# A change to a kernel

A Trainium2 kernel in Tile for eight cores. Each change is traced through the code before it is run; then its result is given, and at the end why.

## The inputs

From the reference program:

~~~python
D_MODEL = 1024
BATCH = 1
SEQ = 512
DEPTH = 2
DA_HEADS = 4
DA_QK_DIM = 64
DA_V_DIM = 2 * DA_QK_DIM
DA_WIDTH = DA_HEADS * DA_V_DIM
Q_BLOCK = 128
HG_HEADS = 4
HG_K = 128
HG_V = 128
HG_KW = HG_HEADS * HG_K
HG_WIDTH = HG_HEADS * HG_V
HG_CHUNK = 64
SG_GROUPS = 8
SG_CHUNK = 128
SG_WIDTH = D_MODEL
SG_GROUP_DIM = SG_WIDTH // SG_GROUPS
REL_BUCKETS = 32
REL_MAX_DIST = 128
D_FF = -(-8 * D_MODEL // (3 * 256)) * 256
N_EVEN = (DEPTH + 1) // 2
N_ODD = DEPTH // 2
EVEN_SPLITS = (DA_WIDTH, DA_WIDTH, DA_WIDTH, HG_KW, HG_KW, HG_KW, HG_WIDTH, HG_WIDTH)
EVEN_IN = sum(EVEN_SPLITS)
ODD_IN = 2 * SG_WIDTH
EPS = 1e-6
kernel_name = 'hybrid_diffattn_hgrn2_sgu_encoder'
_drawn_inputs = setup_float32
def setup_float32(seed: int = 0) -> dict:
    key = jax.random.key(0)
    ks = jax.random.split(key, 22)
    def nrm(k, shape, scale):
        return jax.random.normal(k, shape, jnp.float32) * scale
    return {
        'x': nrm(ks[0], (BATCH, SEQ, D_MODEL), 1.0),
        'rel_bias': nrm(ks[1], (REL_BUCKETS, DA_HEADS), 0.5),
        'norm_mix': 1.0 + nrm(ks[2], (DEPTH, D_MODEL), 0.02),
        'norm_ffn': 1.0 + nrm(ks[3], (DEPTH, D_MODEL), 0.02),
        'norm_final': 1.0 + nrm(ks[4], (D_MODEL,), 0.02),
        'w_in_even': nrm(ks[5], (N_EVEN, D_MODEL, EVEN_IN), D_MODEL ** -0.5),
        'w_out_even': nrm(ks[6], (N_EVEN, DA_WIDTH + HG_WIDTH, D_MODEL), (DA_WIDTH + HG_WIDTH) ** -0.5),
        'lambda_q1': nrm(ks[7], (N_EVEN, DA_QK_DIM), 0.1),
        'lambda_k1': nrm(ks[8], (N_EVEN, DA_QK_DIM), 0.1),
        'lambda_q2': nrm(ks[9], (N_EVEN, DA_QK_DIM), 0.1),
        'lambda_k2': nrm(ks[10], (N_EVEN, DA_QK_DIM), 0.1),
        'da_subln': 1.0 + nrm(ks[11], (N_EVEN, DA_V_DIM), 0.02),
        'hg_lb_fwd': nrm(ks[12], (N_EVEN, HG_KW), 0.1),
        'hg_lb_bwd': nrm(ks[13], (N_EVEN, HG_KW), 0.1),
        'hg_norm': 1.0 + nrm(ks[14], (N_EVEN, HG_V), 0.02),
        'w_in_odd': nrm(ks[15], (N_ODD, D_MODEL, ODD_IN), D_MODEL ** -0.5),
        'sg_norm': 1.0 + nrm(ks[16], (N_ODD, SG_WIDTH), 0.02),
        'sg_w': nrm(ks[17], (N_ODD, SG_GROUPS, SG_CHUNK, SG_CHUNK), SG_CHUNK ** -0.5),
        'sg_b': 1.0 + nrm(ks[18], (N_ODD, SG_GROUPS, SG_CHUNK), 0.1),
        'w_out_odd': nrm(ks[19], (N_ODD, SG_WIDTH, D_MODEL), SG_WIDTH ** -0.5),
        'w_ffn_in': nrm(ks[20], (DEPTH, D_MODEL, 2 * D_FF), D_MODEL ** -0.5),
        'w_ffn_out': nrm(ks[21], (DEPTH, D_FF, D_MODEL), D_FF ** -0.5),
    }
def setup_float32(seed=0):
    import zlib
    import numpy as np
    out = dict(_drawn_inputs(seed))
    spreads = {}
    factors = {'norm_ffn': 3.325,
     'norm_final': 23.544,
     'lambda_q2': 6.661,
     'lambda_k2': 8.0,
     'da_subln': 4.415,
     'hg_norm': 6.483,
     'sg_norm': 106.75,
     'lambda_q1': 64.0,
     'lambda_k1': 64.0,
     'sg_b': 21.487}
    for name, (base, spread) in spreads.items():
        noise = np.random.default_rng([zlib.crc32(name.encode()), seed]).standard_normal(out[name].shape)
        drawn = base * np.exp(spread * noise) if base else spread * noise
        out[name] = __import__('jax').numpy.asarray(drawn.astype(out[name].dtype))
    for name, factor in factors.items():
        out[name] = (out[name] * factor).astype(out[name].dtype)
    return out
def setup_inputs():
    return {k: jnp.asarray(v).astype(jnp.bfloat16) for k, v in setup_float32(0).items()}
~~~

## The kernel

This version passes the check below.

~~~python
import contextlib
import numpy as np
import ml_dtypes
import concourse.bass as bass
from concourse import mybir
ALL = ("core_a", "core_b", "hbm")
BF = mybir.dt.bfloat16
F32 = mybir.dt.float32
ACT = mybir.ActivationFunctionType
OP = mybir.AluOpType
AX = mybir.AxisListType
G = [list(range(8))]
EPS = 1e-6
LEVELS = [64, 32, 16, 8, 4, 2, 1]
NL = 9 * 128
def input_shard_spec():
    return {
        "rel_bias": (None, ("core_a", "core_b")),
        "sg_w": (None, ALL, None, None),
        "sg_b": (None, ALL, None),
        "sg_norm": (None, ALL),
    }
def _bucket(rel):
    n = abs(rel)
    base = 16 if rel > 0 else 0
    if n < 8:
        return base + n
    for i, t in enumerate((12, 16, 23, 32, 46, 64, 91)):
        if n < t:
            return base + 8 + i
    return base + 15
def _scan_matrices():
    M = np.zeros((128, NL), np.float32)
    for li, B in enumerate(LEVELS):
        for t in range(128):
            mid = (t // (2 * B)) * 2 * B + B
            if t >= mid:
                M[mid:t + 1, li * 128 + t] = 1
            else:
                M[t + 1:mid, li * 128 + t] = 1
    for t in range(128):
        M[:t + 1, 7 * 128 + t] = 1
        M[t + 1:, 8 * 128 + t] = 1
    return M
def _block_masks():
    m = np.zeros((128, 5, 32), np.float32)
    for li, B in enumerate((8, 4, 2, 1)):
        for j in range(128):
            for i in range(32):
                jj = j % 32
                if jj // (2 * B) == i // (2 * B) and (jj // B) % 2 == 0 and (i // B) % 2 == 1:
                    m[j, li, i] = 1
    for j in range(128):
        m[j, 4, j % 32] = 1
    return m
CW = NL + 160 + 768
SW = 128 + 128 + 64
def _constants():
    M = _scan_matrices()
    Mr = M.copy()
    for b in range(9):
        Mr[:, b * 128:(b + 1) * 128] = M[::-1, b * 128:(b + 1) * 128][:, ::-1]
    K = _block_masks()
    Kr = K[::-1, :, ::-1]
    cb = np.zeros((8, 128, CW), np.float32)
    for c in range(8):
        cb[c, :, 0:NL] = M if c % 2 == 0 else Mr
        cb[c, :, NL:NL + 160] = (K if c % 2 == 0 else Kr).reshape(128, 160)
        for li, B in enumerate((64, 32, 16)):
            first = ((np.arange(128) // B) % 2 == 0).astype(np.float32)
            kf = first if c % 2 == 0 else 1 - first
            o = NL + 160 + li * 128
            cb[c, :, o:o + 128] = kf
            cb[c, :, o + 384:o + 512] = 1 - kf
    cs = np.zeros((128, SW), np.float32)
    cs[:, 0:128] = np.eye(128)
    cs[:, 128:256] = np.eye(128)[::-1]
    for b in range(4):
        for p in range(16):
            cs[16 * b + p, 256 + 16 * (3 - b) + p] = 1
            cs[64 + 16 * b + p, 256 + 16 * (3 - b) + p] = 1
    cf = np.zeros((8, 128, 258), np.float32)
    for c in range(8):
        for i in range(128):
            cf[c, i, i % 64] = 1
        cf[c, :, 128:256] = 1
        cf[c, :, 64:128] = cf[c, :, 0:64]
        cf[c, :, 256] = 1 - c % 2
        cf[c, :, 257] = c % 2
    oh = np.zeros((32, 2 * 1280), np.float32)
    for c in range(2):
        for d in range(5):
            for m in range(255):
                blk = 128 * (d - 1) * (1 if c % 2 == 0 else -1)
                oh[_bucket(blk + m - 127), c * 1280 + d * 256 + m] = 1
    bf = ml_dtypes.bfloat16
    return cb.astype(bf), cs.astype(bf), cf, oh.astype(bf)
def kernel(tc, ins, outs):
    nc = tc.nc
    PE, DVE, AC, POOL, SP = nc.tensor, nc.vector, nc.scalar, nc.gpsimd, nc.sync
    out = outs[0][0]
    cb_d, cs_d, cf_d, oh_d = (nc.inline_tensor(a, name=n) for a, n in zip(_constants(), ("k_cb", "k_cs", "k_cf", "k_oh")))
    pid = SP.partition_id()
    par = pid % 2
    head = pid // 2
    x = ins["x"][0]
    with contextlib.ExitStack() as st:
        sb = st.enter_context(tc.sbuf_pool(name="sb", bufs=1))
        wk = st.enter_context(tc.sbuf_pool(name="wk", bufs=2))
        bg = st.enter_context(tc.sbuf_pool(name="bg", bufs=4))
        pools = [tc.psum_pool(name="ps", bufs=5), tc.psum_pool(name="pp", bufs=3)]
        pools = [(p, p.__enter__()) for p in pools]
        ps, psd = pools[0][1], pools[1][1]
        def bank(name, dt=F32):
            return ps.tile([128, 512 if dt == F32 else 1024], dt, name=name, tag="ps")
        def bank2(name, dt=F32):
            return psd.tile([128, 512 if dt == F32 else 1024], dt, name=name, tag="pd")
        tc.keep_in_program_order(AC.preload_act_table_set("natural_log_exp_and_others"))
        cs = sb.tile([128, SW], BF, name="cs")
        AC.dma_start(out=cs[:], in_=cs_d[:, :])
        nrow0 = sb.tile([8, 128], BF, name="nrow0")
        POOL.dma_start(out=nrow0[:], in_=ins["norm_mix"][0].rearrange("(k p) -> k p", p=128))
        nrow = sb.tile([35, 128], BF, name="nrow")
        POOL.dma_start(out=nrow[0:16, :], in_=ins["norm_mix"][:, :].rearrange("l (k p) -> (l k) p", p=128))
        oh = sb.tile([32, 1280], BF, name="oh")
        rb = sb.tile([32, 1], BF, name="rb")
        POOL.dma_start(out=rb[:], in_=ins["rel_bias"][:, :])
        POOL.dma_start(out=nrow[16:32, :], in_=ins["norm_ffn"][:, :].rearrange("l (k p) -> (l k) p", p=128))
        POOL.dma_start(out=nrow[32:33, :], in_=ins["hg_norm"][:, :])
        POOL.dma_start(out=nrow[33:34, :], in_=ins["da_subln"][:, :])
        POOL.dma_start(out=nrow[34:35, :], in_=ins["sg_norm"][:, :])
        lamt = sb.tile([128, 4, 64], BF, name="lamt")
        for i, n in enumerate(("lambda_q1", "lambda_k1", "lambda_q2", "lambda_k2")):
            POOL.dma_start(out=lamt[:, i, :], in_=ins[n][0].partition_broadcast(128))
        xt = []
        xr = x.rearrange("(b p) d -> b p d", p=128)
        for a in range(4):
            t = [par * 3, par + 1, 2 - par, 3 - par * 3][a]
            xa = bg.tile([128, 2, 1024], BF, name=f"x{a}", tag="ev") if a % 2 == 0 else xa
            SP.dma_start(out=xa[:, a % 2], in_=xr[bass.ds(t, 1)].squeeze(0))
            xt.append(xa[:, a % 2])
        W = ins["w_in_even"][0].rearrange("(k p) n -> p k n", p=128)
        win = sb.tile([128, 8, 896], BF, name="win", tag="win")
        wtok, wch = win[:, :, 0:384], win[:, :, 384:896]
        def load_w(dst, off):
            SP.dma_start(out=dst, in_=W[:, :, bass.ds(off, 128)])
        cb = sb.tile([128, CW], BF, name="cb")
        cf = sb.tile([128, 258], F32, name="cf")
        load_w(wtok[:, :, 0:128], 2048 + par * 512 + head * 128)
        load_w(wch[:, :, 0:128], 1536 + head * 128)
        SP.dma_start(out=cb[:], in_=cb_d[bass.ds(pid, 1)].squeeze(0))
        load_w(wtok[:, :, 128:256], 3072 + head * 128)
        SP.dma_start(out=oh[:], in_=oh_d[:, bass.ds(par * 1280, 1280)])
        SP.dma_start(out=cf[:], in_=cf_d[bass.ds(pid, 1)].squeeze(0))
        load_w(wch[:, :, 128:256], 512 + head * 128)
        load_w(wch[:, :, 256:384], 0 + head * 128)
        load_w(wtok[:, :, 256:384], 1024 + head * 128)
        load_w(wch[:, :, 384:512], 3584 + head * 128)
        wfi = [None, None]
        def load_wfi(l, gate=None, part=(0, 2)):
            if wfi[l] is None:
                wfi[l] = sb.tile([128, 8, 704], BF, name=f"wfi{l}", tag=("wfi", "win")[l])
            w = wfi[l]
            Wf = ins["w_ffn_in"][l].rearrange("(k p) n -> p k n", p=128)
            for h in range(*part):
                if gate is not None:
                    tc.keep_in_program_order(POOL.tensor_copy(w[0:1, 0, 352 * h:352 * h + 1], gate))
                SP.dma_start(out=w[:, :, 352 * h:352 * h + 352], in_=Wf[:, :, bass.ds(pid * 352 + 2816 * h, 352)])
        wfo = [[None] * 3, [None] * 3]
        def load_wfo(l, c, gate=None, part=(0, 4)):
            m = 96 if c == 2 else 128
            if wfo[l][c] is None:
                wfo[l][c] = sb.tile([128, 8, 1024], BF, name=f"wfo{l}{c}", tag=f"wfo{c}")
            w = wfo[l][c]
            Wo = ins["w_ffn_out"][l].rearrange("(r f) n -> f r n", r=8)
            for q in range(*part):
                if gate is not None:
                    tc.keep_in_program_order(POOL.tensor_copy(w[0:1, 2 * q, 0:1], gate))
                SP.dma_start(out=w[0:m, 2 * q:2 * q + 2], in_=Wo[c * 128:c * 128 + m, 2 * q:2 * q + 2])
        MT = cb[:, 0:NL]
        masks = cb[:, NL:NL + 160].rearrange("p (l i) -> p l i", i=32)
        I, J = cs[:, 0:128], cs[:, 128:256]
        half_k = cb[:, NL + 160:NL + 544].rearrange("p (l i) -> p l i", l=3)
        half_q = cb[:, NL + 544:NL + 928].rearrange("p (l i) -> p l i", l=3)
        P64, P64b = cs[0:64, 256:320], cs[64:128, 256:320]
        fold, foldp, onesf = cf[:, 0:64], cf[:, 0:128], cf[:, 128:256]
        m0, m1 = cf[:, 256:257], cf[:, 257:258]
        nhalf = sb.tile([128, 64], F32, name="nhalf")
        DVE.memset(nhalf[:], -0.5)
        neg1 = sb.tile([128, 1], F32, name="neg1")
        DVE.memset(neg1[:], -1.0)
        ones128 = sb.tile([128, 128], BF, name="ones128")
        DVE.memset(ones128[:], 1.0)
        onesb = ones128[:, 0:1]
        one1 = sb.tile([1, 128], BF, name="one1")
        DVE.memset(one1[:], 1.0)
        def warm(n, r=1):
            w = bank("warm")
            rhs = ones128[:].unsqueeze(1).broadcast_to([128, r, 128])
            for i in range(n):
                tc.keep_in_program_order(PE.matmul(w[:, 0:128 * r].rearrange("p (r t) -> p r t", r=r), lhsT=ones128[:], rhs=rhs, start=True, stop=True))
        def rstd_of(ms, name, eps=True):
            w = ms.shape[-1]
            r = sb.tile([ms.shape[0], w], F32, name=name)
            if eps:
                POOL.tensor_scalar(r[:], ms, EPS, None, OP.add)
                ms = r[:]
            POOL.tensor_tensor(r[:], ms, nhalf[0:ms.shape[0], 0:w], OP.pow)
            return r
        epst = sb.tile([128, 1], F32, name="epst")
        DVE.memset(epst[:], EPS)
        def rstd_act(ms, out_, tmp):
            AC.activation(tmp, ms, ACT.Ln, bias=epst[0:ms.shape[0]])
            AC.activation(out_, tmp, ACT.Exp, scale=-0.5)
        def sig(dst, src, n, name, tag=None):
            e = wk.tile([128, n], BF, name=name + "e", tag="sge")
            AC.activation(e[:], src, ACT.Exp, scale=-1.0)
            DVE.tensor_scalar(e[:], e[:], 2.0 ** 63, None, OP.min)
            l = wk.tile([128, n], F32, name=name + "l", tag="sgl")
            AC.activation(l[:], e[:], ACT.Ln, bias=1.0)
            AC.activation(dst, l[:], ACT.Exp, scale=-1.0)
        warm(50)
        gT0 = sb.tile([128, 8], F32, name="gT0")
        pt = bank("pg0", BF)
        PE.transpose(pt[:, 0:8], nrow0[:], I[0:8, 0:8])
        DVE.tensor_copy(gT0[:], pt[:, 0:8])
        hnT = sb.tile([128, 8, 512], BF, name="hnT", tag="hn")
        ssx = sb.tile([128, 4], F32, name="ssx")
        for a in range(4):
            junk = wk.tile([128, 1024], BF, name="junk", tag="junk")
            if a % 2 == 0:
                AC.activation(junk[:], xt[a], ACT.Square, scale=1.0 / 32, accum_out=ssx[:, a:a + 1])
            else:
                DVE.scalar_tensor_tensor(junk[:], xt[a], 1.0 / 1024, xt[a], OP.mult, OP.mult, accum_out=ssx[:, a:a + 1])
            r = sb.tile([128, 2], F32, name=f"rx{a}")
            rstd_act(ssx[:, a:a + 1], r[:, 0:1], r[:, 1:2])
            dr = wk.tile([128, 128], BF, name="dr", tag="vn")
            AC.activation(dr[:], I, ACT.Copy, scale=r[:, 0:1])
            T = slice(a * 128, (a + 1) * 128)
            for h in range(2):
                tp = bank("tp")
                for k in range(4):
                    PE.matmul(tp[:, k * 128:(k + 1) * 128], lhsT=xt[a][:, h * 512 + k * 128:h * 512 + (k + 1) * 128], rhs=dr[:], start=True, stop=True)
                if h == 0:
                    DVE.tensor_tensor(hnT[:, 0:4, T], tp[:].rearrange("p (k t) -> p k t", k=4), gT0[:, 0:4].unsqueeze(2).broadcast_to([128, 4, 128]), OP.mult)
                else:
                    DVE.tensor_tensor(hnT[:, 4:6, T], tp[:, 0:256].rearrange("p (k t) -> p k t", k=2), gT0[:, 4:6].unsqueeze(2).broadcast_to([128, 2, 128]), OP.mult)
                    for k in range(2, 4):
                        AC.activation(hnT[:, 4 + k, T], tp[:, k * 128:(k + 1) * 128], ACT.Copy, scale=gT0[:, 4 + k:5 + k])
        kk = sb.tile([128, 4, 128], BF, name="kk")
        itok = sb.tile([128, 4, 128], BF, name="itok", tag="s6")
        vtok = sb.tile([128, 4, 128], BF, name="vtok", tag="s7")
        payA = sb.tile([128, 8, 4, 16], BF, name="payA")
        payB = sb.tile([128, 8, 4, 16], BF, name="payB")
        pz = bank("pz")
        for a in range(4):
            z = pz[:, a * 128:(a + 1) * 128]
            for k in range(8):
                PE.matmul(z, lhsT=hnT[:, k, a * 128:(a + 1) * 128], rhs=wtok[:, k, 0:128], start=k == 0, stop=k == 7)
        def chan(lo, n, name):
            p = bank(name)
            for k in range(8):
                PE.matmul(p[:, 0:n], lhsT=wch[:, k, lo:lo + 128], rhs=hnT[:, k, 0:n], start=k == 0, stop=k == 7)
            return p
        def tok(lo, tiles, name):
            p = bank(name)
            for a in range(tiles):
                for k in range(8):
                    PE.matmul(p[:, a * 128:(a + 1) * 128], lhsT=hnT[:, k, a * 128:(a + 1) * 128], rhs=wtok[:, k, lo:lo + 128], start=k == 0, stop=k == 7)
            return p
        pq = chan(0, 512, "pq")
        ez = sb.tile([128, 512], BF, name="ez")
        lT = sb.tile([128, 4, 128], BF, name="lT", tag="s5")
        for u in range(2):
            U = slice(256 * u, 256 * u + 256)
            AC.activation(ez[:, U], pz[:, U], ACT.Exp, scale=-1.0)
            DVE.tensor_scalar(ez[:, U], ez[:, U], 2.0 ** 63, None, OP.min)
            AC.activation(lT[:, 2 * u:2 * u + 2, :], ez[:, U].rearrange("p (a i) -> p a i", a=2), ACT.Ln, bias=1.0)
        gT = sb.tile([128, 35], F32, name="gT")
        pt = bank("pg", BF)
        PE.transpose(pt[:, 0:35], nrow[:], I[0:35, 0:35])
        DVE.tensor_copy(gT[:], pt[:, 0:35])
        gmix1, gffn = gT[:, 8:16], [gT[:, 16:24], gT[:, 24:32]]
        hgc = gT[:, 32:33]
        subc = sb.tile([128, 1], F32, name="subc")
        DVE.tensor_scalar(subc[:], gT[:, 33:34], 0.8, None, OP.mult)
        bd = nc.dram_tensor("bd_scr", [1408], BF)
        brow = sb.tile([1, 1408], BF, name="brow", tag="wfo2")
        POOL.memset(brow[:, 1280:1408], 0.0)
        for lo, hi in ((0, 512), (512, 1024), (1024, 1280)):
            pb = bank("pb")
            PE.matmul(pb[0:1, 0:hi - lo], lhsT=rb[:], rhs=oh[:, lo:hi], start=True, stop=True)
            DVE.tensor_copy(brow[:, lo:hi], pb[0:1, 0:hi - lo])
        SP.dma_start(out=bd[:], in_=brow[0])
        hank = sb.tile([128, 5, 128], BF, name="hank")
        bap = bd[:]
        hank_src = bass.AP(bap.tensor, bap.offset, [[1, 128], [256, 5], [1, 128]])
        SP.dma_start(out=hank[:], in_=hank_src)
        xown = sb.tile([128, 512], BF, name="xown")
        xo = x.rearrange("(b r p) (h f) -> r h b p f", b=4, p=16, h=2)
        for h in range(2):
            SP.dma_start(out=xown[64 * h:64 * h + 64, :], in_=xo[bass.ds(pid, 1)].squeeze(0)[h])
        woe = sb.tile([128, 8, 1024], BF, name="woe", tag="wo")
        for q in range(2):
            SP.dma_start(out=woe[:, 4 * q:4 * q + 4], in_=ins["w_out_even"][0].rearrange("(k p) n -> p k n", p=128)[:, 4 * q:4 * q + 4])
        load_wfi(0)
        wuv = sb.tile([128, 8, 256], BF, name="wuv")
        Wd = ins["w_in_odd"][0].rearrange("(k p) n -> p k n", p=128)
        load_wfo(0, 0)
        r4 = lambda t: t[:].rearrange("p (a i) -> p a i", a=4)
        qT = sb.tile([128, 512], BF, name="qT", tag="s0")
        dk = sb.tile([128, 512], BF, name="dk", tag="s1")
        dq = sb.tile([128, 256], BF, name="dq")
        E = sb.tile([128, 9, 4, 128], BF, name="E", tag="wfo1")
        def decays(c):
            for a in range(4):
                pd = bank2("pd")
                PE.matmul(pd[:, 0:384], lhsT=lT[:, a, :], rhs=MT[:, c * 384:(c + 1) * 384], start=True, stop=True)
                AC.activation(E[:, 3 * c:3 * c + 3, a, :], pd[:, 0:384].rearrange("p (l i) -> p l i", l=3), ACT.Exp, scale=-1.0)
        lz = wk.tile([128, 512], F32, name="lz", tag="sgl")
        AC.activation(lz[:], ez[:], ACT.Ln, bias=1.0)
        fz = wk.tile([128, 512], BF, name="fz", tag="sge")
        AC.activation(fz[:], lz[:], ACT.Exp, scale=-1.0)
        decays(0)
        DVE.tensor_tensor(kk[:].rearrange("p a i -> p (a i)"), ez[:], fz[:], OP.mult)
        kT = sb.tile([128, 512], BF, name="kT", tag="s2")
        tk = bank("tk", BF)
        for a in range(4):
            PE.transpose(tk[:, a * 128:(a + 1) * 128], kk[:, a, :], I)
        DVE.tensor_copy(kT[:], tk[:, 0:512])
        decays(1)
        sq = wk.tile([128, 512], BF, name="sq", tag="act")
        sig(sq[:], pq[:], 512, "sq")
        DVE.tensor_tensor(qT[:], sq[:], pq[:], OP.mult)
        pi = tok(128, 4, "pi")
        pk = chan(128, 512, "pk")
        decays(2)
        pq2 = chan(256, 256, "pq2")
        AC.activation(dk[:], pk[:], ACT.Copy)
        AC.activation(dq[:], pq2[:, 0:256], ACT.Copy, scale=0.125)
        AC.activation(itok[:], r4(pi), ACT.Copy)
        smaj = lambda ap: ap.rearrange("p (b R t) -> p b R t", b=2, R=8)
        km = sb.tile([128, 3, 512], BF, name="km")
        qm = sb.tile([128, 3, 512], BF, name="qm")
        for m_, t_, h_ in ((km, kT, half_k), (qm, qT, half_q)):
            for l in (2, 0, 1):
                (POOL if l == 2 else DVE).tensor_tensor(m_[:, l].rearrange("p (a i) -> p a i", a=4), r4(t_), h_[:, l, :].unsqueeze(1).broadcast_to([128, 4, 128]), OP.mult)
        Kx = sb.tile([128, 8, 512], BF, name="Kx", tag="wfo2")
        Qx = sb.tile([128, 8, 512], BF, name="Qx")
        Ef = E[:].rearrange("p l a i -> p l (a i)")
        DVE.tensor_tensor(Kx[:, 0:3], Ef[:, 0:3], km[:], OP.mult)
        bc = lambda t, n: t[:].unsqueeze(1).broadcast_to([128, n, 512])
        DVE.tensor_tensor(Kx[:, 3:6], Ef[:, 3:6], bc(kT, 3), OP.mult)
        DVE.tensor_tensor(Qx[:, 0:3], Ef[:, 0:3], qm[:], OP.mult)
        DVE.tensor_tensor(Qx[:, 3:6], Ef[:, 3:6], bc(qT, 3), OP.mult)
        DVE.tensor_tensor(Kx[:, 6], Ef[:, 6], kT[:], OP.mult)
        POOL.tensor_tensor(Kx[:, 7], Ef[:, 8], kT[:], OP.mult)
        DVE.tensor_tensor(Qx[:, 6], Ef[:, 6], qT[:], OP.mult)
        POOL.tensor_tensor(Qx[:, 7], Ef[:, 7], qT[:], OP.mult)
        xk = lambda l, a: Kx[:, l, a * 128:(a + 1) * 128]
        xq = lambda l, a: Qx[:, l, a * 128:(a + 1) * 128]
        T32 = sb.tile([128, 4], F32, name="T32")
        DVE.tensor_scalar(T32[:], E[:, 7, :, 127], m0, None, OP.mult)
        DVE.scalar_tensor_tensor(T32[:], E[:, 7, :, 0], m1, T32[:], OP.mult, OP.add)
        QX = sb.tile([128, 3, 128], BF, name="QX")
        DVE.tensor_scalar(QX[:, 0, :], xq(7, 2), T32[:, 1:2], None, OP.mult)
        DVE.tensor_scalar(QX[:, 2, :], xq(7, 3), T32[:, 2:3], None, OP.mult)
        DVE.tensor_scalar(QX[:, 1, :], QX[:, 2, :], T32[:, 1:2], None, OP.mult)
        attT = sb.tile([128, 4, 128], BF, name="attT")
        pat = bank2("pat")
        for a in range(4):
            PE.matmul(pat[:, a * 128:(a + 1) * 128], lhsT=xk(0, a), rhs=xq(0, a), start=a == 0, stop=False, skip_group_check=True)
        for l, B in ((1, 64), (2, 32)):
            for a in range(4):
                for q in range(128 // B):
                    s2 = slice(B * q, B * q + B)
                    c2 = slice(a * 128 + B * q, a * 128 + B * q + B)
                    PE.matmul(pat[s2, c2], lhsT=Kx[:, l, c2], rhs=Qx[:, l, c2], start=False, stop=False, skip_group_check=True)
        ess = []
        for qa in range(2):
            es, rs = [], []
            ess.append((es, rs))
            for s in range(2):
                pss = bank("pss")
                P = slice(64 * s, 64 * s + 64)
                PE.matmul(pss[:], lhsT=dq[P, qa * 128:(qa + 1) * 128], rhs=dk[P, :], start=True, stop=False)
                PE.matmul(pss[:], lhsT=J, rhs=hank[:, 1 - qa:5 - qa, :], start=False, stop=True)
                nm = sb.tile([128, 1], F32, name=f"nm{qa}{s}")
                DVE.tensor_reduce(nm[:], pss[:], AX.X, OP.max, negate=True)
                e = wk.tile([128, 512], BF, name=f"e{s}", tag=("hi", "lo")[s])
                sm = sb.tile([128, 1], F32, name=f"sm{qa}{s}")
                AC.activation(e[:], pss[:], ACT.Exp, bias=nm[:], accum_out=sm[:])
                r = sb.tile([128, 1], F32, name=f"r{qa}{s}")
                DVE.reciprocal(r[:], sm[:])
                es.append(e)
                rs.append(r)
        attc = sb.tile([128, 6, 128], BF, name="attc")
        PAIRS = [(0, 1), (0, 2), (0, 3), (1, 2), (1, 3), (2, 3)]
        rhsq = {(0, 1): xq(7, 1), (0, 2): QX[:, 0, :], (0, 3): QX[:, 1, :], (1, 2): xq(7, 2), (1, 3): QX[:, 2, :], (2, 3): xq(7, 3)}
        msk = sb.tile([128, 5, 4, 32], BF, name="msk")
        for l0, l1 in ((4, 5), (0, 4)):
            pm = bank("pm")
            n = l1 - l0
            vm = pm[:, 0:n * 128].rearrange("p (l a i) -> p l a i", l=n, a=4)
            for lv in range(l0, l1):
                for a in range(4):
                    for q in range(4):
                        s1 = slice(a * 128 + 32 * q, a * 128 + 32 * q + 32)
                        s2 = slice(32 * q, 32 * q + 32)
                        L, R = (kT[:, s1], qT[:, s1]) if lv == 4 else (Kx[:, 3 + lv, s1], Qx[:, 3 + lv, s1])
                        PE.matmul(vm[s2, lv - l0, a, :], lhsT=L, rhs=R, start=True, stop=True)
            DVE.tensor_tensor(msk[:, l0:l1], vm, masks[:, l0:l1, :].unsqueeze(2).broadcast_to([128, n, 4, 32]), OP.mult)
        for half in range(2):
            pc = bank("pc")
            for i in range(3):
                pr = PAIRS[half * 3 + i]
                PE.matmul(pc[:, i * 128:(i + 1) * 128], lhsT=xk(7, pr[0]), rhs=rhsq[pr], start=True, stop=True)
            AC.activation(attc[:, half * 3:half * 3 + 3, :], pc[:, 0:384].rearrange("p (c i) -> p c i", i=128), ACT.Copy)
        pv_ = tok(256, 4, "pv_")
        AC.activation(vtok[:], r4(pv_), ACT.Copy)
        pg_ = chan(384, 256, "pg_")
        sg = wk.tile([128, 256], BF, name="sg", tag="xc")
        sig(sg[:], pg_[:, 0:256], 256, "sg")
        DVE.tensor_tensor(payA[:, :, 2:4, :].rearrange("p R b t -> p b R t"), smaj(pg_[:, 0:256]), smaj(sg[:]), OP.mult)
        warm(8)
        le = sb.tile([128, 2, 64], F32, name="le")
        POOL.tensor_tensor(le[:, 0], lamt[:, 0], lamt[:, 1], OP.mult)
        POOL.tensor_tensor(le[:, 1], lamt[:, 2], lamt[:, 3], OP.mult)
        ls = sb.tile([128, 2], F32, name="ls")
        DVE.tensor_reduce(ls[:], le[:], AX.X, OP.add)
        lx = sb.tile([128, 2], F32, name="lx")
        AC.activation(lx[:], ls[:], ACT.Exp)
        nlam = sb.tile([128, 1], F32, name="nlam")
        DVE.scalar_tensor_tensor(nlam[:], lx[:, 1:2], -0.2, lx[:, 0:1], OP.add, OP.subtract)
        pTs = []
        for qa in range(2):
            es, rs = ess[qa]
            c2 = sb.tile([128, 1], F32, name=f"c2{qa}")
            DVE.tensor_tensor(c2[:], rs[1][:], nlam[:], OP.mult)
            dg = wk.tile([128, 2, 128], BF, name="dg", tag="vn")
            DVE.tensor_scalar(dg[:, 0], I, rs[0][:], None, OP.mult)
            DVE.tensor_scalar(dg[:, 1], I, c2[:], None, OP.mult)
            tp = bank("tpp")
            for k in range(4):
                for s_ in range(2):
                    PE.matmul(tp[:, k * 128:(k + 1) * 128], lhsT=es[s_][:, k * 128:(k + 1) * 128], rhs=dg[:, s_], start=s_ == 0, stop=s_ == 1)
            pT = wk.tile([128, 4, 128], BF, name="pT", tag="pT")
            pTs.append(pT)
            for h in range(2):
                H = slice(2 * h, 2 * h + 2)
                src = tp[:].rearrange("p (k q) -> p k q", k=4)[:, H]
                if h == 0:
                    DVE.tensor_copy(pT[:, H], src)
                else:
                    AC.activation(pT[:, H], src, ACT.Copy)
        pa4 = pat[:].rearrange("p (a i) -> p a i", a=4)
        for l in (4, 0, 1, 2, 3):
            for q in range(4):
                s2 = slice(32 * q, 32 * q + 32)
                PE.matmul(pa4[s2, :, s2], lhsT=I[:, s2], rhs=msk[:, l], start=False, stop=l == 3, skip_group_check=True)
        DVE.tensor_copy(attT[:, 0:2], pa4[:, 0:2])
        AC.activation(attT[:, 2:4], pa4[:, 2:4], ACT.Copy)
        po = bank2("po")
        for b in range(4):
            o_ = po[:, b * 128:(b + 1) * 128]
            for a in range(b):
                PE.matmul(o_, lhsT=itok[:, a, :], rhs=attc[:, PAIRS.index((a, b)), :], start=a == 0, stop=False)
            PE.matmul(o_, lhsT=itok[:, b, :], rhs=attT[:, b, :], start=b == 0, stop=True)
        DVE.tensor_copy(payB[:, :, 0:2, :].rearrange("p R b t -> p b R t"), smaj(po[:, 0:256]))
        AC.activation(payB[:, :, 2:4, :].rearrange("p R b t -> p b R t"), smaj(po[:, 256:512]), ACT.Copy)
        for qa in range(2):
            pv = bank2("pv")
            for k in range(4):
                PE.matmul(pv[:, 0:128], lhsT=vtok[:, k, :], rhs=pTs[qa][:, k, :], start=k == 0, stop=k == 3)
            DVE.tensor_copy(payA[:, :, qa, :], pv[:, 0:128].rearrange("p (R t) -> p R t", R=8))
        for p, _ in reversed(pools):
            p.__exit__(None, None, None)
        ps = st.enter_context(tc.psum_pool(name="ps2", bufs=8))
        warm(24)
        gA = sb.tile([128, 8, 4, 16], BF, name="gA")
        gB = sb.tile([128, 8, 4, 16], BF, name="gB")
        fl = lambda t: t[:].rearrange("p R b t -> p R (b t)")
        with tc.collective(replica_groups=G, shared_outs=[gA[:], gB[:]], sems=2) as cc:
            ra, rb_ = cc.sems
            i1 = cc.remote_dma_broadcast_einops(fl(gB), fl(payB), remote_sem=rb_, rearrange="R p S f -> S p R f")
            i2 = cc.remote_dma_broadcast_einops(fl(gA), fl(payA), remote_sem=ra, rearrange="R p S f -> S p R f")
            cc.wait_inc(rb_, i1, acquire=[gB[:]])
            cc.wait_inc(ra, i2, acquire=[gA[:]])
        oT = sb.tile([128, 8, 64], BF, name="oT")
        b4 = lambda ap: ap.rearrange("p h (b t) -> p h b t", b=4)
        def rev(ap):
            d = [list(e) for e in ap.ap]
            st_, n = d[2]
            d[2] = [-st_, n]
            return bass.AP(ap.tensor, ap.offset + st_ * (n - 1), d)
        ob = sb.tile([128, 4, 64], BF, name="ob")
        og = sb.tile([128, 4, 64], BF, name="og")
        oa = sb.tile([128, 4, 64], BF, name="oa")
        sqo = wk.tile([128, 512], BF, name="sqo", tag="act")
        obf = ob[:].rearrange("p h t -> p (h t)")
        lo_, hi_ = slice(0, 2), slice(2, 4)
        src_a = (gA[:, 0::2, 0:2, :], rev(gA[:, 1::2, 0:2, :]))
        src_g = (gA[:, 0::2, 2:4, :], rev(gA[:, 1::2, 2:4, :]))
        DVE.tensor_tensor(b4(ob[:]), gB[:, 0::2, :, :], rev(gB[:, 1::2, :, :]), OP.add)
        DVE.tensor_tensor(sqo[:, 256:512], obf, obf, OP.mult)
        for u in range(2):
            AC.activation(b4(sqo[:, 0:256].rearrange("p (h t) -> p h t", h=4))[:, :, 2 * u:2 * u + 2, :], src_a[u], ACT.Square)
        for u in range(2):
            b2 = slice(2 * u, 2 * u + 2)
            DVE.tensor_tensor(b4(og[:])[:, :, b2, :], src_g[u], b4(ob[:])[:, :, b2, :], OP.mult)
            DVE.tensor_copy(b4(oa[:])[:, :, b2, :], src_a[u])
        pso = bank("pso")
        rso = wk.tile([128, 512], F32, name="rso", tag="ft")
        rsb = wk.tile([128, 512], BF, name="rsb", tag="xc")
        for u, src, gc in ((1, og, hgc), (0, oa, subc[:])):
            U = slice(256 * u, 256 * u + 256)
            PE.matmul(pso[:, U], lhsT=ones128[:], rhs=sqo[:, U], start=True, stop=True)
            AC.activation(rso[:, U], pso[:, U], ACT.Ln, scale=1.0 / 128, bias=epst[:])
            AC.activation(rsb[:, U], rso[:, U], ACT.Exp, scale=-0.5)
            DVE.scalar_tensor_tensor(oT[:, 4 * u:4 * u + 4, :].rearrange("p h t -> p (h t)"), src[:].rearrange("p h t -> p (h t)"), gc, rsb[:, U], OP.mult, OP.mult)
        def proj_begin(res):
            p = bank("op")
            for i, r in enumerate(res):
                PE.matmul(p[:], lhsT=I, rhs=r[:], start=i == 0, stop=False, skip_group_check=True)
            return p
        def proj_steps(p, steps, last):
            n = len(steps)
            for i, (l, w) in enumerate(steps):
                for h in range(2):
                    PE.matmul(p[64 * h:64 * h + 64, :], lhsT=l, rhs=w[:, 512 * h:512 * h + 512], start=False, stop=last and i == n - 1, skip_group_check=True)
        def rms_own(s, name):
            pp = bank("rpp")
            PE.matmul(pp[:, 0:1], lhsT=foldp, rhs=s[:], start=True, stop=True)
            s2 = sb.tile([128, 1], F32, name=name + "q")
            DVE.tensor_scalar(s2[:], pp[:, 0:1], EPS, None, OP.add)
            return rstd_of(s2[:], name + "t", eps=False)
        def spread(p, name, g):
            hi = wk.tile([128, 512], BF, name=name + "hi", tag="hi")
            lo = wk.tile([128, 512], BF, name=name + "lo", tag="lo")
            DVE.tensor_copy(hi[:, 0:256], p[:, 0:256])
            AC.activation(hi[:, 256:512], p[:, 256:512], ACT.Copy)
            mine = wk.tile([128, 4, 128], BF, name=name + "m", tag="mine")
            ptr = [bank("gt0", BF), bank("gt1", BF)]
            for j in range(4):
                PE.transpose(ptr[j // 2][:, (j % 2) * 128:(j % 2) * 128 + 128], hi[:, j * 128:(j + 1) * 128], I)
            gv = g.rearrange("p (h j) -> p j h", h=2)
            for q in range(2):
                gq = gv[:, 2 * q:2 * q + 2, :].unsqueeze(3).broadcast_to([128, 2, 2, 64])
                DVE.tensor_tensor(mine[:, 2 * q:2 * q + 2, :].rearrange("p j (h t) -> p j h t", h=2), ptr[q][:, 0:256].rearrange("p (j h t) -> p j h t", j=2, h=2), gq, OP.mult)
            warm(4, 4)
            junk = wk.tile([128, 512], BF, name="junk2", tag="junk")
            s = sb.tile([128, 1], F32, name=name + "s")
            AC.activation(junk[:], p[:], ACT.Square, scale=1.0 / 32, accum_out=s[:])
            r1 = rms_own(s, name)
            warm(4, 4)
            sd = sb.tile([64, 64], F32, name=name + "sd")
            DVE.tensor_scalar(sd[:], fold[0:64], r1[0:64], None, OP.mult)
            pp = bank("npp")
            PE.matmul(pp[:, 0:64], lhsT=onesf[0:64], rhs=sd[:], start=True, stop=True)
            warm(2, 4)
            r = sb.tile([128, 64], F32, name=name + "r")
            DVE.tensor_copy(r[:], pp[:, 0:64])
            DVE.tensor_tensor(lo[:], p[:], hi[:], OP.subtract)
            ev = [bg.tile([128, 8, 2, 128], BF, name=f"{name}e{q}", tag="ev") for q in range(2)]
            ra = sb.tile([128, 8, 64], F32, name=name + "ra", tag="ra")
            with tc.collective(replica_groups=G, shared_outs=[ev[0][:], ev[1][:], ra[:]], sems=3) as cc:
                incs = []
                for q in range(2):
                    incs.append(cc.remote_dma_broadcast_einops(ev[q][:].rearrange("p R j t -> p R (j t)"), mine[:, 2 * q:2 * q + 2, :].rearrange("p j t -> p (j t)"), remote_sem=cc.sems[q], repeat="R p f -> S p R f"))
                incs.append(cc.remote_dma_broadcast_einops(ra[:], r[:], remote_sem=cc.sems[2], repeat="R p f -> S p R f"))
                for q in range(2):
                    cc.wait_inc(cc.sems[q], incs[q], acquire=[ev[q][:]])
                cc.wait_inc(cc.sems[2], incs[2], acquire=[ra[:]])
            return (hi, lo), ev, ra, r[0:1, 0:1]
        KT = [[0, 1, 4, 5], [2, 3, 6, 7]]
        woo = [None]
        def load_woo(q, gate):
            if q == 0:
                woo[0] = sb.tile([128, 8, 1024], BF, name="woo", tag="wo")
            tc.keep_in_program_order(POOL.tensor_copy(woo[0][0:1, 4 * q, 0:1], gate))
            SP.dma_start(out=woo[0][:, 4 * q:4 * q + 4], in_=ins["w_out_odd"][0].rearrange("(k p) n -> p k n", p=128)[:, 4 * q:4 * q + 4])
        def ffn(l, p0, name):
            res, ev, ra, g0 = spread(p0, name, gffn[l])
            if l == 0:
                load_wfo(0, 2, gate=g0)
                load_woo(0, g0)
                for o in (128, 0):
                    tc.keep_in_program_order(POOL.tensor_copy(wuv[0:1, 0, o:o + 1], g0))
                    SP.dma_start(out=wuv[:, :, o:o + 128], in_=Wd[:, :, bass.ds(pid * 128 + 8 * o, 128)])
            else:
                load_wfo(1, 0, gate=g0, part=(3, 4))
                load_wfo(1, 1, gate=g0)
                load_wfo(1, 2, gate=g0, part=(0, 2))
            banks = [bank(f"f{i}") for i in range(6)]
            for q in range(2):
                for c in range(3):
                    m = 96 if c == 2 else 128
                    for gu in range(2):
                        for i, k in enumerate(KT[q]):
                            rhs = ev[q][:, :, k % 4 - 2 * q, 64 * (k // 4):64 * (k // 4) + 64]
                            PE.matmul(banks[2 * c + gu][0:m, :].rearrange("m (R t) -> m R t", R=8), lhsT=wfi[l][:, k, 352 * gu + 128 * c:352 * gu + 128 * c + m], rhs=rhs, start=q == 0 and i == 0, stop=q == 1 and i == 3)
            raf = ra[:].rearrange("p R t -> p (R t)")
            p = None
            for c in range(3):
                m = 96 if c == 2 else 128
                pg, pu = banks[2 * c], banks[2 * c + 1]
                t = wk.tile([128, 512], F32, name="ft", tag="ft")
                DVE.tensor_tensor(t[0:m, :], pg[0:m, :], raf[0:m, :], OP.mult)
                sl = wk.tile([128, 512], F32, name="sl", tag="sl")
                AC.activation(sl[0:m, :], t[0:m, :], ACT.Silu)
                DVE.tensor_tensor(sl[0:m, :], sl[0:m, :], raf[0:m, :], OP.mult)
                act = wk.tile([128, 512], BF, name="act", tag="act")
                DVE.tensor_tensor(act[0:m, :], pu[0:m, :], sl[0:m, :], OP.mult)
                ga = sb.tile([128, 8, 64], BF, name=f"ga{c}", tag=f"s{5 + c}")
                with tc.collective(replica_groups=G, shared_outs=[ga[0:m]], sems=1) as cc:
                    (recv,) = cc.sems
                    inc = cc.remote_dma_broadcast_einops(ga[0:m], act[0:m, :].rearrange("p (R t) -> p R t", R=8), remote_sem=recv, rearrange="R p S f -> S p R f")
                    cc.wait_inc(recv, inc, acquire=[ga[0:m]])
                if c == 0:
                    p = proj_begin(res)
                if c == 2 and l == 0:
                    load_wfo(1, 0, gate=act[0:1, 0:1], part=(0, 2))
                if c == 1 and l == 1:
                    load_wfo(1, 2, gate=act[0:1, 0:1], part=(2, 4))
                proj_steps(p, [(ga[0:m, R, :], wfo[l][c][0:m, R, :]) for R in range(8)], c == 2)
            return p
        sgw = sb.tile([128, 128], BF, name="sgw")
        POOL.dma_start(out=sgw[:], in_=ins["sg_w"][0, 0])
        sgb = sb.tile([1, 128], BF, name="sgb")
        POOL.dma_start(out=sgb[:], in_=ins["sg_b"][0])
        gfin = sb.tile([128, 512], BF, name="gfin")
        for h in range(2):
            POOL.dma_start(out=gfin[64 * h:64 * h + 64, :], in_=ins["norm_final"][512 * h:512 * h + 512].partition_broadcast(64))
        load_wfo(0, 1, gate=payA[0:1, 0, 0, 0:1])
        p = proj_begin([xown])
        proj_steps(p, [(oT[:, k, :], woe[:, k, :]) for k in (4, 5, 6, 7, 0, 1, 2, 3)], True)
        p = ffn(0, p, "fa_")
        swT = sb.tile([128, 128], BF, name="swT")
        pt = bank("psw", BF)
        PE.transpose(pt[:, 0:128], sgw[:], I)
        DVE.tensor_copy(swT[:], pt[:, 0:128])
        res, ev, ra, g0 = spread(p, "od_", gmix1)
        load_woo(1, g0)
        nat = lambda ap: ap.rearrange("p R (b t) -> p b R t", b=4)
        N4 = lambda ap: ap.rearrange("p (b R t) -> p b R t", b=4, R=8)
        pvv, puu = bank("pvv"), bank("puu")
        for p_, o_ in ((pvv, 128), (puu, 0)):
            for q in range(2):
                for i, k in enumerate(KT[q]):
                    rhs = nat(ev[q][:, :, k % 4 - 2 * q, 64 * (k // 4):64 * (k // 4) + 64])
                    PE.matmul(N4(p_[:]), lhsT=wuv[:, k, o_:o_ + 128], rhs=rhs, start=q == 0 and i == 0, stop=q == 1 and i == 3)
        vT = sb.tile([128, 512], BF, name="vT", tag="s0")
        uT = sb.tile([128, 512], BF, name="uT", tag="s1")
        vr_ = wk.tile([128, 512], F32, name="vr_", tag="ft")
        ur_ = wk.tile([128, 512], F32, name="ur_", tag="ft")
        DVE.tensor_tensor(N4(vr_[:]), N4(pvv[:]), nat(ra[:]), OP.mult)
        AC.activation(vT[:], vr_[:], ACT.Gelu)
        vq = wk.tile([128, 512], BF, name="vq", tag="hn")
        DVE.tensor_tensor(vq[:], vT[:], vT[:], OP.mult)
        vts = wk.tile([128, 512], BF, name="vts", tag="xc")
        DVE.tensor_scalar(vts[:], vT[:], gT[:, 34:35], None, OP.mult)
        pss_ = bank("pvs")
        for b in range(4):
            PE.matmul(pss_[:, b:b + 1], lhsT=vq[:, b * 128:(b + 1) * 128], rhs=onesb, start=True, stop=True)
        vss = sb.tile([128, 4], F32, name="vss")
        DVE.tensor_copy(vss[:], pss_[:, 0:4])
        pvt = bank("pvt", BF)
        for b in range(4):
            PE.transpose(pvt[:, b * 128:(b + 1) * 128], vts[:, b * 128:(b + 1) * 128], I)
        warm(7, 4)
        vg = sb.tile([128, 4, 128], BF, name="vg", tag="s2")
        DVE.tensor_copy(vg[:], pvt[:, 0:512].rearrange("p (b c) -> p b c", b=4))
        DVE.tensor_tensor(N4(ur_[:]), N4(puu[:]), nat(ra[:]), OP.mult)
        AC.activation(uT[:], ur_[:], ACT.Gelu)
        tc.keep_in_program_order(AC.preload_act_table_set("natural_log_exp_and_others"))
        vsa = sb.tile([128, 8, 4], F32, name="vsa")
        with tc.collective(replica_groups=G, shared_outs=[vsa[:]], sems=1) as cc:
            (recv,) = cc.sems
            inc = cc.remote_dma_broadcast_einops(vsa[:], vss[:], remote_sem=recv, repeat="R p f -> S p R f")
            cc.wait_inc(recv, inc, acquire=[vsa[:]])
        load_wfi(1, gate=vss[0:1, 0:1], part=(0, 1))
        vs1 = sb.tile([128, 4], F32, name="vs1")
        DVE.tensor_reduce(vs1[:], vsa[:].rearrange("p R b -> p b R"), AX.X, OP.add)
        vr = sb.tile([128, 4], F32, name="vr")
        AC.activation(vs1[:], vs1[:], ACT.Ln, scale=1.0 / 1024, bias=epst[:])
        AC.activation(vr[:], vs1[:], ACT.Exp, scale=-0.5)
        pgt = bank("pgate")
        PE.matmul(pgt[:].rearrange("c (b p) -> c b p", b=4), lhsT=one1[:, 0:128], rhs=sgb[:].unsqueeze(1).broadcast_to([1, 4, 128]), start=True, stop=False, skip_group_check=True)
        for b in range(4):
            vn = wk.tile([128, 128], BF, name="vn", tag="vn")
            DVE.tensor_scalar(vn[:], vg[:, b, :], vr[:, b:b + 1], None, OP.mult)
            PE.matmul(pgt[:, b * 128:(b + 1) * 128], lhsT=vn[:], rhs=swT[:], start=False, stop=b == 3, skip_group_check=True)
        warm(6, 4)
        gpay = sb.tile([128, 8, 64], BF, name="gpay", tag="s3")
        DVE.tensor_tensor(nat(gpay[:]), N4(pgt[:]), N4(uT[:]), OP.mult)
        ggot = sb.tile([128, 8, 64], BF, name="ggot", tag="s4")
        with tc.collective(replica_groups=G, shared_outs=[ggot[:]], sems=1) as cc:
            (recv,) = cc.sems
            inc = cc.remote_dma_broadcast_einops(ggot[:], gpay[:], remote_sem=recv, rearrange="R p S f -> S p R f")
            cc.wait_inc(recv, inc, acquire=[ggot[:]])
        load_wfi(1, gate=gpay[0:1, 0, 0:1], part=(1, 2))
        load_wfo(1, 0, gate=gpay[0:1, 0, 0:1], part=(2, 3))
        p = proj_begin(res)
        proj_steps(p, [(ggot[:, k, :], woo[0][:, k, :]) for k in range(8)], True)
        p = ffn(1, p, "fb_")
        tc.keep_in_program_order(AC.preload_act_table_set("natural_log_exp_and_others"))
        pgf = wk.tile([128, 512], F32, name="pgf", tag="ft")
        DVE.tensor_tensor(pgf[:], p[:], gfin[:], OP.mult)
        junk = wk.tile([128, 512], BF, name="junk3", tag="junk")
        s = sb.tile([128, 1], F32, name="fs")
        AC.activation(junk[:], p[:], ACT.Square, scale=1.0 / 32, accum_out=s[:])
        pp = bank("rpp")
        PE.matmul(pp[:, 0:1], lhsT=foldp, rhs=s[:], start=True, stop=True)
        r = sb.tile([128, 2], F32, name="fr")
        rstd_act(pp[:, 0:1], r[:, 0:1], r[:, 1:2])
        hn = wk.tile([128, 512], BF, name="hnf", tag="hi")
        fin = sb.tile([128, 8, 512], BF, name="fin", tag="hn")
        ov = out.rearrange("(b R p) (h f) -> h b p R f", b=4, R=8, h=2)
        with tc.collective(replica_groups=G, shared_outs=[fin[0:64], fin[64:128]], sems=2) as cc:
            incs = []
            for h in range(2):
                H = slice(64 * h, 64 * h + 64)
                if h == 0:
                    DVE.tensor_scalar(hn[H], pgf[H], r[H, 0:1], None, OP.mult)
                else:
                    AC.activation(hn[H], pgf[H], ACT.Copy, scale=r[H, 0:1])
                incs.append(cc.remote_dma_broadcast_einops(fin[H], hn[H], remote_sem=cc.sems[h], repeat="R p f -> S p R f"))
            for h in range(2):
                cc.wait_inc(cc.sems[h], incs[h], acquire=[fin[64 * h:64 * h + 64]])
        for h in range(2):
            for b in range(4):
                r0 = 64 * h + 16 * b
                (SP, AC)[b % 2].dma_start(out=ov[h, b], in_=fin[r0:r0 + 16])
~~~

## The check

Each version is built for the chip and then run in the instruction-level simulator with its race detector on. The run must end, and the outputs must be finite and agree with the reference within bounds. A version can fail by a data race, a semaphore race, a deadlock, NaN or inf, wrong values, a read of memory that it has not written, or a refusal by the build. The simulator fills memory that was never written with NaN and refuses most reads of bytes that still belong to an earlier tile. Tile gives a tile its slot at its first write; tiles of one tag take their slots in the order in which the code first writes them, while other ready work may be reordered; a deadlock over slots is found when the kernel is built. The race detector takes semaphore waits and drains, with what follows from them, as order. Queue order serves between TensorE's matmuls and transposes, except in the row-tile case below; on another engine it does not order a compute instruction's write after an earlier compute instruction's read, whatever the distance. It also counts as data races, when nothing orders them, two engines on one PSUM bank and 32-partition quadrant, reads included; two matmuls from different row tiles of one tiling mode into one bank and quadrant; and two Pool instructions in which different Q7 cores both read or both write the same 16 partitions, the cores being counted from each operand's start partition. A wait on an engine's compute instruction covers its earlier compute instructions. Most reads of SBUF or PSUM bytes last written under another tensor's name are refused, padding included.

## Change 1, to the kernel above

~~~diff
--- before.py
+++ after.py
@@ -3,6 +3,7 @@
 import ml_dtypes
 import concourse.bass as bass
 from concourse import mybir
+from concourse.libnrt import PhysicalAddress, get_dma_mask_from_physical, logical_to_physical_core_id
 ALL = ("core_a", "core_b", "hbm")
 BF = mybir.dt.bfloat16
 F32 = mybir.dt.float32
@@ -716,17 +717,22 @@
         hn = wk.tile([128, 512], BF, name="hnf", tag="hi")
         fin = sb.tile([128, 8, 512], BF, name="fin", tag="hn")
         ov = out.rearrange("(b R p) (h f) -> h b p R f", b=4, R=8, h=2)
-        with tc.collective(replica_groups=G, shared_outs=[fin[0:64], fin[64:128]], sems=2) as cc:
-            incs = []
-            for h in range(2):
-                H = slice(64 * h, 64 * h + 64)
-                if h == 0:
-                    DVE.tensor_scalar(hn[H], pgf[H], r[H, 0:1], None, OP.mult)
-                else:
-                    AC.activation(hn[H], pgf[H], ACT.Copy, scale=r[H, 0:1])
-                incs.append(cc.remote_dma_broadcast_einops(fin[H], hn[H], remote_sem=cc.sems[h], repeat="R p f -> S p R f"))
-            for h in range(2):
-                cc.wait_inc(cc.sems[h], incs[h], acquire=[fin[64 * h:64 * h + 64]])
+        for h in range(2):
+            H = slice(64 * h, 64 * h + 64)
+            if h == 0:
+                DVE.tensor_scalar(hn[H], pgf[H], r[H, 0:1], None, OP.mult)
+            else:
+                AC.activation(hn[H], pgf[H], ACT.Copy, scale=r[H, 0:1])
+        with tc.collective(replica_groups=G, shared_outs=[fin[:]], sems=1) as cc:
+            (recv,) = cc.sems
+            for arm in tc.SwitchCoreId([mybir.EngineType.Pool], n=512):
+                first = arm.logical - arm.logical % 8
+                phys = [logical_to_physical_core_id(first + c, arm.node_id_4, trn_type="TRN2") for c in range(8)]
+                to = PhysicalAddress.from_phys(phys[0], node_id=arm.node_id_4)
+                masks = [get_dma_mask_from_physical(f, phys[0]) for f in phys]
+                cc.remote_dma(fin[:, arm.logical % 8, :], hn[:], remote_sem=recv, pid=to.pnc, routing_id=to.rid, dma_engine_mask=masks[arm.logical % 8])
+                if arm.logical % 8 == 0:
+                    cc.wait_inc(recv, sum(m.bit_count() for m in masks), acquire=[fin[:]])
         for h in range(2):
             for b in range(4):
                 r0 = 64 * h + 16 * b
~~~

### Trace

1. The diff, hunk by hunk.
   - Imports: `PhysicalAddress, get_dma_mask_from_physical, logical_to_physical_core_id`. No buffer is touched.
   - Tail, first part: the two writes of `hn` (partitions 0-63 by Vector, 64-127 by Scalar) move out of the collective, with the same operands.
   - Tail, second part: two `remote_dma_broadcast_einops` with two semaphores become one `cc.remote_dma` per core, inside `tc.SwitchCoreId([mybir.EngineType.Pool], n=512)`, with one semaphore `recv`. `shared_outs` becomes `[fin[:]]`.
   - Tail, third part: the two `wait_inc` calls become one, under `if arm.logical % 8 == 0`.
   - The eight stores `(SP, AC)[b % 2].dma_start(out=ov[h, b], in_=fin[r0:r0 + 16])` are unchanged. Pool tag "hn" of `sb` stays.

2. Writers of `hn`. `DVE.tensor_scalar(hn[H], pgf[H], r[H, 0:1], None, OP.mult)` covers 0-63 and `AC.activation(hn[H], pgf[H], ACT.Copy, scale=r[H, 0:1])` covers 64-127. Does `hn[:]` as a DMA source include an unwritten partition? Both halves are whole 512-column rows, so 128 x 512 is fully written under that name. Both writers precede the send in code and share the tile with it, so Tile's tracking makes the send wait for both. Closed.

3. Shapes of the send. `fin[:, arm.logical % 8, :]` is [128, 512] bf16 and `hn[:]` is [128, 512] bf16, 1024 bytes per partition on each side, with no cast. The old broadcast with `repeat="R p f -> S p R f"` put sender R's piece at `fin[:, R, :]`. For logical 0 the index is 0, for logical 3 it is 3, for logical 7 it is 7: the same layout. The slot order is kept on whatever core receives.

4. Destination. For logical 0, `first = 0`; for 3, `first = 0`; for 7, `first = 0`; for 11 it would be 8. Thus `phys` lists the eight cores of the group, and `to = PhysicalAddress.from_phys(phys[0], ...)` is always the group's first core. All eight sends, core 0's own included, land in core 0's `fin`. No arm names another destination. The old broadcast delivered each piece to all eight cores.

5. Semaphore on core 0. Sender c uses `masks[c] = get_dma_mask_from_physical(phys[c], phys[0])`, and the wait takes `sum(m.bit_count() for m in masks)`. Can the wait pass with a piece missing? The Trainium skill's DMA page states that each participating engine posts a strongly ordered increment after its data. If each mask bit stands for one engine's increment, the sum equals the total over eight senders, and nothing less reaches it. How `cc.remote_dma` counts internally is not in the printed lines. With that reading the single wait on core 0 covers all eight columns of `fin`. No second wait on `recv` exists that a partial count could satisfy. Closed as far as the lines show.

6. Cores 1 to 7. Trip for logical 1: the arm sends to core 0, then `if arm.logical % 8 == 0` is false, so no wait is traced. The same holds for logical 4 and logical 7. No increment reaches their `recv`, so the absent wait cannot hang them. Nothing in these arms puts a byte into the local `fin` either.

7. Question: do those cores still read `fin`? The stores stand after the switch, outside any condition:
   `for h in range(2): for b in range(4): ... (SP, AC)[b % 2].dma_start(out=ov[h, b], in_=fin[r0:r0 + 16])`.
   The first trip has r0 = 0 on SP, a middle one h = 0, b = 3 has r0 = 48 on the Scalar queue, and the last, h = 1, b = 3, has r0 = 112. Each reads all 8 x 512 columns of its 16 partitions. The program is the same on every core, so core 1 runs all eight reads.

8. What lies in these bytes on core 1? `fin = sb.tile([128, 8, 512], BF, name="fin", tag="hn")` is in `sb`, bufs=1, and the other tile of that pool and tag is `hnT = sb.tile([128, 8, 512], BF, name="hnT", tag="hn")`. The tile `vq` has tag "hn" too, but in pool `wk`. Both `sb` tiles are 8 x 512 x 2 = 8192 bytes per partition, so `fin` lies exactly on the bytes of `hnT`. Those were last written by the normalised input of the first layer, under the name `hnT`. Could the listing in `shared_outs=[fin[:]]` or `acquire=[fin[:]]` count as a write? `acquire` is reached only in core 0's arm, and a declaration moves no data. So on cores 1 to 7 the stores read bytes last written under another tensor's name, which the check refuses. If the read were let through, their output would hold `hnT` values rather than the final rows.

9. Remaining places. On core 0, an incoming write could precede the last read of `hnT`: `shared_outs=[fin[:]]` covers the whole tile as the two halves did before, and the last `hnT` reads are the early projections, which feed data exchanged in many later collectives. Core 0's stores come after its wait on all eight pieces. Reuse of `hn` (tag "hi", two slots) has no later tile, so no overwrite follows the send. SBUF growth is nil, and no PSUM bank is touched.

10. Weighing. The gather into core 0 is coherent: shapes, slots and the count agree. The unconditional stores on the seven other cores read a `fin` that no instruction or arriving DMA fills there, on every schedule. A builder refusal of the per-core send is possible but no printed line shows one. The forecast is a refused read of another tile's bytes when core 1 or a later one reaches its output stores, with wrong values as the lesser alternative.

Verdict before the run: it reads memory that it has not written, or goes out of bounds (chance of passing: 14 in 100).

### Result

The version read memory that it had not written, or went out of bounds.

~~~text
concourse.bass_interp.WorkerFailure: Worker process crashed during simulation: 2 (exit code 1), 4 (exit code 1), 6 (exit code 1), 7 (exit code 1)
Worker 2 raised RuntimeError: Attempt to read data for sbuf tensor fin_1559 (id: 203) accessed memory that's potentially conflicting with
- hnT_214 (line 228, id: 23)
(The other workers' errors are in this exception's `raised`, and on stderr.)
~~~

## Trying a fix

Steps 7 and 8 found this fault: worker 2 crashed reading `fin_1559` (id 203) over the bytes of `hnT_214` (id 23, line 228). Workers 4, 6 and 7 also exited; their texts are not printed. The fix lets only the core that receives the gather store `fin`.

~~~diff
--- before.py
+++ after.py
@@ -734,6 +734,8 @@
                 if arm.logical % 8 == 0:
                     cc.wait_inc(recv, sum(m.bit_count() for m in masks), acquire=[fin[:]])
-        for h in range(2):
-            for b in range(4):
-                r0 = 64 * h + 16 * b
-                (SP, AC)[b % 2].dma_start(out=ov[h, b], in_=fin[r0:r0 + 16])
+        for arm in tc.SwitchCoreId([mybir.EngineType.Pool], n=512):
+            if arm.logical % 8 == 0:
+                for h in range(2):
+                    for b in range(4):
+                        r0 = 64 * h + 16 * b
+                        POOL.dma_start(out=ov[h, b], in_=fin[r0:r0 + 16])
~~~

The eight stores now run only in the arm of the group's first core, on Pool, the engine that the switch names, and they wait for the announced count. No other core reads `fin`. The main risk is that the check compares every core's output: cores 1 to 7 no longer write theirs, and NaN or wrong values would follow. A smaller risk is the count of `recv` or the second switch. Chance of passing: 50 in 100.

The patched version passed the check.

The run confirms that, with the eight stores confined to the first core's arm, the check passes though cores 1 to 7 write no output; the patched version was not run on a chip. It cures the fault and keeps the gather. It gives up issuing the stores from SP and Scalar.

## Why change 1 failed

The deciding rule, from the stated check, is that most reads of SBUF or PSUM bytes last written under another tensor's name are refused, those of the output stores here among them. `shared_outs` and `acquire` write nothing; the declared count makes later accesses of `fin` wait. Before the change, the `repeat="R p f -> S p R f"` pushes filled `fin` on all eight cores. On a chip the failing version would store stale `hnT` bytes on seven of them (not run), so likely only the checker objects.

The trace in hindsight. The forecast of the trace was right, and steps 7 and 8 decided it. Step 6 is false in "No increment reaches their `recv`": the join pads the other arms up to the largest announced count, so later accesses of `fin` wait for that count there too. No hang follows and no data arrives either way.

Step 10's "wrong values as the lesser alternative" is not borne out: the patched version passes with no output written on cores 1 to 7, so their output likely does not count, though no printed line says so. Step 5 rested on the unprinted counting inside `cc.remote_dma`; the patched version carries the same sends and count, which settles it for the simulator.

What steps 5 and 9 call core 0's wait is only a declaration: it executes nothing, and the later stores of `fin` are what wait. Step 9's ordering of incoming writes after the reads of `hnT` rests on `shared_outs=[fin[:]]`, which no printed run tests alone.

To carry over. When a broadcast is turned into a gather on one core, check that every unconditional read after it has a writer on each of the other cores; a wait or a declared output fills no bytes.
